# A change to a kernel

A Trainium2 kernel in raw Bass. Each change is traced through the code before it is run; then its result is given, and at the end why.

## The inputs

From the reference program:

~~~python
D_MODEL = 1024
BATCH = 1
SEQ = 512
DEPTH = 1
PLE_DIM = 256
HEAD_DIM = 64
FOX_HEADS = 8
SB_HEADS = 8
FOX_WIDTH = FOX_HEADS * HEAD_DIM
SB_WIDTH = SB_HEADS * HEAD_DIM
D_FF = 2816
Q_BLOCK = 128
EPS = 1e-6
FORGET_BIAS_INIT = 2.0
IN_SIZES = (FOX_WIDTH, FOX_WIDTH, FOX_WIDTH, FOX_HEADS, SB_WIDTH, SB_WIDTH, SB_WIDTH, D_MODEL, D_MODEL)
IN_WIDTH = 3 * FOX_WIDTH + FOX_HEADS + 3 * SB_WIDTH + 2 * D_MODEL
HY_WIDTH = 512
HY_ORDER = 2
SHORT_CONV = 3
FILTER_EMB = 33
FILTER_HIDDEN = 64
DECAY_TARGET = 1e-2
FAST_DECAY = 0.3
SLOW_DECAY = 1.5
MIN_DECAY = math.log(DECAY_TARGET) / SLOW_DECAY
MAX_DECAY = math.log(DECAY_TARGET) / FAST_DECAY
MLA_HEADS = 8
QK_NOPE = 64
QK_ROPE = 32
QK_DIM = QK_NOPE + QK_ROPE
V_DIM = 64
Q_LORA = 384
KV_LORA = 256
ATTN_WIDTH = MLA_HEADS * V_DIM
ROPE_THETA = 10000.0
IN_COLS = 4 * HY_WIDTH + Q_LORA + KV_LORA + QK_ROPE + ATTN_WIDTH + 2 * D_MODEL
_drawn_inputs = setup_inputs
def setup_inputs(seed=0):
    out = dict(first_inputs(seed))
    for name, value in second_inputs(seed + 1).items():
        if name != "x":
            out[name + "_2"] = value
    return out
def setup_inputs(seed=0):
    import zlib
    import numpy as np
    out = dict(_drawn_inputs(seed))
    spreads = {}
    factors = {'ffn1_norm': 2.677,
     'forget_bias': 33.728,
     'q_norm': 7.198,
     'k_norm': 7.061,
     'ffn2_norm': 3.365,
     'ple_norm': 26.434,
     'g_norm_2': 8.0,
     'b_gate_2': 21.549,
     'b_short_2': 8.0,
     'b_f1_2': 8.0,
     'freq_1_2': 8.0,
     'b_f2_2': 8.0,
     'freq_2_2': 8.0,
     'hy_bias_2': 3.904,
     'g_cq_2': 64.0,
     'w_uq_2': 2.817,
     'g_ckv_2': 64.0,
     'g_qn_2': 64.0,
     'g_kn_2': 64.0}
    for name, (base, spread) in spreads.items():
        noise = np.random.default_rng([zlib.crc32(name.encode()), seed]).standard_normal(out[name].shape)
        drawn = base * np.exp(spread * noise) if base else spread * noise
        out[name] = __import__('jax').numpy.asarray(drawn.astype(out[name].dtype))
    for name, factor in factors.items():
        out[name] = (out[name] * factor).astype(out[name].dtype)
    return out
~~~

## The kernel

This version passes the check below. Parts that the changes do not touch are left out, as marked.

~~~python
from contextlib import ExitStack
import math
import numpy as np
import concourse.bass as bass
from concourse import mybir
F32 = mybir.dt.float32
F32R = mybir.dt.float32r
ACT = mybir.ActivationFunctionType
ALU = mybir.AluOpType
AXX = mybir.AxisListType.X
P = 128
D = 1024
T = 512
DT = D // P
TT = T // P
DFF = 2816
FH = DFF // P // 2
HEADS = 8
HD = 64
# ... lines 20 to 24 left out
QKD = 96
WIDTH = {"k": 1024, "d": FH * P, "p": 10 * P, "q": 5 * P}
# ... lines 27 to 33 stand in the diff
    ("ffn2_down1", 8, "d"), ("ple", 8, "p"), ("spectra1_rest", 3, "k"),
    ("mla_cq", 3, "k"), ("mla_ckv", 2, "k"), ("mla_kr", 1, "k"), ("mla_z", 3, "k"),
# ... lines 36 to 39 left out
BASE, RUNS = {}, []
# ... lines 41 to 43 left out
    BASE[_name] = _u
# ... lines 45 to 63 left out
AREA_COLS = 1280
def build(nc, wk, wd, wp, wq, x_in, p_in, vec_in, constf_in, constr_in, rope_in, decay_in, pos_in,
          wf1_in, wf2_in, wf3_in, hyb_in, out, hidden_dram, spec_dram, x_dram):
    ctx = ExitStack()
    def sem(name):
        return ctx.enter_context(nc.semaphore(name))
    with ctx:
        def keep(name, shape, dt=F32):
            return ctx.enter_context(nc.sbuf_tensor(name, shape, dt))
        h_hi = keep("h_hi", [P, DT, T], F32R)
        h_lo = keep("h_lo", [P, DT, T], F32R)
# ... lines 75 to 77 left out
        arena0 = nc.sbuf_base - 109 * 1024
        xT = keep("xT", [P, DT, T])
        raw = [keep(f"raw{s}", [P, FH * P]) for s in range(2)]
        vec = keep("vec", [P, VEC_COLS])
        constf = keep("constf", [P, 4, P])
# ... lines 83 to 89 stand in the diff
        ident, block_ones, ones, before = (constf[:, i, :] for i in range(4))
        ident_r, neg_tri, neg_ones, mask_qk, mask_kq = (constr[:, i, :] for i in range(5))
        head_sq = [square, sumsq]
        first_square = [square, std]
        def at(kib, name, shape, dt=F32):
            return nc.alloc_sbuf_tensor_at(name, shape, dt, offset=arena0 + int(kib * 1024))
# ... lines 96 to 102 left out
        ya_hi = at(0, "ya_hi", [P, 4, T], F32R)
        ya_lo = at(8, "ya_lo", [P, 4, T], F32R)
        yb_hi = at(16, "yb_hi", [P, 4, T], F32R)
        yb_lo = at(24, "yb_lo", [P, 4, T], F32R)
        prob_odd = at(16, "prob_odd", [P, TT, T])
        fk_lo = at(24, "fk_lo", [P, HEADS, T], F32R)
        fq_both = at(40, "fq_both", [P, HEADS, T], F32R)
        fq_hi = at(56, "fq_hi", [P, HEADS, T], F32R)
# ... lines 111 to 116 stand in the diff
        sk_both = at(64, "sk_both", [P, HEADS, T], F32R)
        v32s = at(80, "v32s", [P, TT, T])
# ... lines 119 to 121 left out
        weight = [at(103, "weight", [P, AREA_COLS]), scratch[:, 3 * T:3 * T + AREA_COLS]]
        merged_hi = at(32, "merged_hi", [P, DT, T], F32R)
        merged_lo = at(48, "merged_lo", [P, DT, T], F32R)
        gate = [at(64 + 4 * i, f"gate{i}", [P, 2, T]) for i in range(2)]
# ... lines 126 to 171 left out
        def bank(b, n=512):
            return psum[:, 512 * b:512 * b + n]
# ... lines 174 to 177 left out
        lo_ready = sem("lo_ready")
        unit_done = sem("unit_done")
# ... lines 180 to 213 left out
        def split_hi(act, u, k=0):
            s, w = u % 2, WIDTH[class_of[u]]
            act.wait_ge(landed[s], 16 * (u // 2 + 1) + k * 8)
            if not (isinstance(k, int) and u < 2):
                act.wait_ge(unit_done, u - 1 + k)
            act.activation(whi[s][:, 0:w], raw[s][:, 0:w], ACT.Copy).then_inc(hi_ready, 1)
        def split_hi_to(act, u):
            while next_hi[0] < min(u, UNITS):
                split_hi(act, next_hi[0])
                next_hi[0] += 1
        def products(pe, dst, terms, start=True, stop=True, **kw):
            n = len(terms)
            for i, (s_hi, s_lo, m_hi, m_lo) in enumerate(terms):
                pe.matmul(dst, s_hi, m_hi, start=start and i == 0, stop=False, **kw)
                pe.matmul(dst, s_hi, m_lo, start=False, stop=False, **kw)
                last = pe.matmul(dst, s_lo, m_hi, start=False, stop=stop and i == n - 1, **kw)
            return last
        def linear_piece(pe, dst, u, m_hi, m_lo, first, n, of):
            for c, (a, b) in enumerate(weight_chunks(u, first, n), first):
                last = products(pe, dst, [(a, b, m_hi[:, c, :], m_lo[:, c, :])], start=c == 0, stop=c == of - 1)
            if first + n == of:
                last.then_inc(unit_done, 1)
# ... lines 236 to 239 left out
        def linear(pe, dst, u, m_hi, m_lo, n, first=0, chunk_ready=None, ready_base=0, signal=True):
            for c, (a, b) in enumerate(weight_chunks(u, first, n)):
                if chunk_ready is not None:
                    pe.wait_ge(chunk_ready, ready_base + c + 1)
# ... lines 244 to 249 stand in the diff
                pe.wait_ge(chunk_ready, 2 * j + 2)
            for t, b in enumerate(banks):
# ... lines 252 to 255 left out
                last = products(pe, bank(b), terms, start=j == 0, stop=j == of - 1)
            last.then_inc(unit_done, 1)
        x_landed = [sem(f"x_landed{i}") for i in range(4)]
        x_stored = sem("x_stored")
        vec_landed = sem("vec_landed")
        const_landed = sem("const_landed")
        constr_landed = sem("constr_landed")
        constr_ready = sem("constr_ready")
        x_updated = sem("x_updated")
        squared = sem("squared")
        summed = sem("summed")
# ... lines 267 to 344 left out
        def update_loop(dve, base, banks, scale, squares, gain=None):
# ... lines 346 to 363 left out
            signals = [sem(f"ffn_{s}") for s in ("gate", "sigmoid", "silu", "scaled", "mid", "mid_hi", "mid_ready")]
# ... lines 365 to 473 left out
        other = (slice(HD, P), slice(0, HD))
        class FoxAttention:
# ... lines 476 to 481 left out
            def tensor_scores(self, pe, h):
                for t in range(TT):
# ... lines 484 to 486 left out
                    rows = slice(t * P, (t + 1) * P)
# ... lines 488 to 491 left out
            def tensor_turn(self, pe, h, s):
# ... lines 493 to 499 left out
                for t in range(s, TT):
                    last = pe.transpose(psum[:, 512 * (4 + s % 2) + t * P:512 * (4 + s % 2) + (t + 1) * P],
# ... lines 502 to 557 left out
            def copy_transpose(self, act, h, s):
# ... lines 559 to 563 left out
                src, dst = psum[:, 512 * (4 + s % 2) + a:512 * (5 + s % 2)], probT[s % 2][:, a:T]
                act.activation(dst, src, ACT.Copy).then_inc((self.copied0, self.copied1)[s % 2], 1)
            def scalar_outputs(self, act, h):
                for s in range(TT):
# ... lines 568 to 573 stand in the diff
                rows = main[h % 2]
                act.activation(ya_hi[rows, h // 2, :], bank(6)[rows, :], ACT.Copy).then_inc(self.out_hi, 1)
# ... lines 576 to 600 left out
            def vector_outputs(self, dve, h):
                rows = main[h % 2]
                dve.wait_ge(self.out_hi, h + 1)
                dve.tensor_tensor(ya_lo[rows, h // 2, :], bank(6)[rows, :],
                                  ya_hi[rows, h // 2, :].bitcast(F32), ALU.subtract).then_inc(self.out, 1)
        fox = FoxAttention()
        class FoxProjections:
            def __init__(self):
                (self.sq, self.sum, self.std, self.rstd, self.f32, self.hi, self.ready, self.cleared, self.forget,
# ... lines 610 to 619 stand in the diff
                        elif j:
                            pe.wait_ge(filters.spec, 6 if j == 1 else 8)
                        linear(pe, bank(j % 4), u, h_hi, h_lo, DT, chunk_ready=norm.ready if j == 0 else None,
                               ready_base=norm.base)
                    if j:
                        pe.wait_ge(self.sq, j)
                        if j > 2:
# ... lines 627 to 635 stand in the diff
                                    bank_ready={4: (self.std, 7), 5: (self.std, 8), 6: (self.forget, 1)} if j == 0 else {})
            def scalar(self, act):
                act.wait_ge(constr_landed, 16)
# ... lines 639 to 645 stand in the diff
                            act.wait_ge(self.sum, j - 1)
                        act.activation(head_sq[j % 2][:, :], bank(j % 4), ACT.Square).then_inc(self.sq, 1)
# ... lines 648 to 651 left out
                    if j:
# ... lines 653 to 659 left out
                        act.activation(rstd[:, :], std[:, :], ACT.Exp, scale=-0.5).then_inc(self.rstd, 1)
                        act.wait_ge(self.f32, i + 1)
# ... lines 662 to 685 stand in the diff
                any_finite = constf.rearrange("p a t -> p (a t)")
                for h in range(HEADS):
                    rows = other[h % 2]
                    row = vec[rows, VEC["head_row"] + h:VEC["head_row"] + h + 1]
                    dve.tensor_scalar(fq_hi[rows, h, :], any_finite[rows, :], 0.0, row, ALU.mult,
                                      ALU.add).then_inc(self.cleared, 1)
                dve.tensor_scalar(small[:, 31:32], col("q_norm"), HD ** -0.5, None, ALU.mult).then_inc(self.cleared, 1)
                for i in range(8):
# ... lines 694 to 696 left out
                    if i == 4:
                        dve.wait_ge(filters.stored, 64)
# ... lines 699 to 704 left out
                    for e in range(2):
                        h = 2 * (i % 4) + e
                        lo = fq_both[other[e], h, :] if i < 4 else fk_lo[main[e], h, :]
                        dve.tensor_tensor(lo, src[main[e], :], whole[main[e], h, :].bitcast(F32),
                                          ALU.subtract).then_inc(self.ready, 1)
                    for e in range(2):
                        h = 2 * (i % 4) + e
# ... lines 712 to 721 stand in the diff
                dve.memset(prob[:, 1, :], 1.0).then_inc(self.forget, 1)
# ... lines 723 to 728 stand in the diff
                for rows in (slice(32, 64), slice(96, 128)):
# ... lines 730 to 739 stand in the diff
                self.hi, self.ready, self.v = (sem(f"stick_{x}") for x in ("hi", "qk_ready", "v"))
            def tensor_unit(self, pe, j, first=0, n=DT):
                u = BASE["sb_q"] + j
                if first == 0:
                    pe.wait_ge(lo_ready, u + 1)
                    pe.wait_ge(*((fox.exped, TT * (HEADS - 1) + j + 1) if j < 4 else (self.ready, 4 * (j - 3))))
                linear_piece(pe, bank(j % 4), u, h_hi, h_lo, first, n, DT)
            def tensor(self, pe):
                for j in range(2, 8):
                    self.tensor_unit(pe, j)
                for j in range(4):
                    pe.wait_ge(fox.out, HEADS)
                    pe.wait_ge(lo_ready, BASE["sb_v"] + j + 1)
                    linear_by_token(pe, (4, 5, 6, 7), BASE["sb_v"] + j, j, 4, h_hi, h_lo,
                                    bank_ready={7: (merge1.seven_read, 9)} if j == 0 else {})
                    if j == 0:
                        pe.wait_ge(self.ready, 24)
                        stick.tensor_z(pe, 0)
            def scalar(self, act):
                for j in range(8):
# ... lines 760 to 765 stand in the diff
                                act.activation(sq_hi[rows, 2 * j + e, :], bank(j)[main[e], :], ACT.Copy,
                                               scale=HD ** -0.5).then_inc(self.hi, 1)
                        else:
                            act.activation(sk_both[main[e], 2 * (j - 4) + e, :], bank(j % 4)[main[e], :],
                                           ACT.Copy).then_inc(self.hi, 1)
                    if j == 2:
                        act.preload_act_table(ACT.Sigmoid)
                    if 2 <= j < 6:
                        merge1.scalar_sigmoid(act, 2 * j - 4)
                        merge1.scalar_sigmoid(act, 2 * j - 3)
                split_hi_to(act, BASE["sb_v"] + 3)
                stick.scalar_softplus(act, 0)
                split_hi_to(act, BASE["sb_v"] + 4)
                act.wait_ge(unit_done, BASE["sb_v"] + 4)
                for t in range(TT):
                    act.activation(v32s[:, t, :], bank(4 + t), ACT.Copy).then_inc(self.v, 1)
# ... lines 782 to 799 left out
        stickp = StickProjections()
        class StickBreaking:
            def __init__(self):
                (self.z, self.az, self.e, self.l, self.sp, self.masked, self.hi, self.ready, self.sums, self.weight,
                 self.outputs, self.out_hi, self.out) = (
                    sem(f"stick_{x}") for x in ("z", "abs", "exp", "ln", "softplus", "masked", "sp_hi", "sp_ready",
# ... lines 806 to 811 left out
            def tensor_z(self, pe, h):
                if h >= 2:
                    pe.wait_ge(self.weight, h - 1)
                for s in range(TT):
                    keys = slice(s * P, (s + 1) * P)
                    for q in (sq_hi, sq_lo):
                        last = pe.matmul(self.zone(h, s), sk_both[:, h, keys], q[:, h, s * P:T],
                                         start=s != 3 and q is sq_hi, stop=q is sq_lo, skip_group_check=True)
                last.then_inc(self.z, 1)
            def tensor_sums(self, pe, h):
                pe.wait_ge(self.ready, h + 1)
                for s in range(TT):
                    for j in range(s, TT):
                        tri = neg_tri if j == s else neg_ones
                        for sp in (sp_hi, sp_lo):
                            pe.matmul(self.zone(h, s, (j - s) * P), tri, sp[:, AREA[j]:AREA[j] + T - j * P],
                                      start=False, stop=False, skip_group_check=True)
                    last = pe.matmul(self.zone(h, s, 0, P), ident_r, mask_kq, start=False, stop=True,
                                     skip_group_check=True)
# ... lines 831 to 857 stand in the diff
                    act.preload_act_table_set("natural_log_exp_and_others")
                act.wait_ge(self.z, h + 1)
                if h >= 2:
                    act.wait_ge(self.ready, h - 1)
                act.activation(buf[:, :], self.whole(h), ACT.Abs).then_inc(self.az, 1)
                act.wait_ge(self.az, h + 1)
                act.activation(buf[:, :], buf[:, :], ACT.Exp, scale=-1.0).then_inc(self.e, 1)
                act.wait_ge(self.e, h + 1)
                act.activation(buf[:, :], buf[:, :], ACT.Ln, bias=1.0).then_inc(self.l, 1)
            def scalar_weight(self, act, h):
                act.wait_ge(self.sums, h + 1)
                if h >= 2:
                    act.wait_ge(self.outputs, h - 1)
                act.activation(weight[h % 2][:, :], self.whole(h), ACT.Exp).then_inc(self.weight, 1)
# ... lines 872 to 898 stand in the diff
                    dve.wait_ge(self.sp, h + 1)
# ... lines 900 to 905 stand in the diff
                    dve.tensor_copy(sp_hi[:, :], buf[:, :]).then_inc(self.hi, 1)
# ... lines 907 to 913 left out
        stick = StickBreaking()
        class SplitMerge:
            signals = [sem(f"merge_{x}") for x in ("gate", "part", "sum", "hi", "ready")]
            def __init__(self, n):
                self.gate, self.part, self.sum, self.hi, self.ready = SplitMerge.signals
# ... lines 919 to 930 stand in the diff
                    if p >= 2:
                        pe.wait_ge(self.part, self.parts + DT + 2 * p - 2)
                    else:
# ... lines 934 to 941 stand in the diff
                        self.wait_other(pe, p)
                    for g in range(2):
                        linear(pe, bank(side + 2 + g), u, yb_hi, yb_lo, 4, first=4 * g, signal=g == 1)
                for b in range(DT):
                    pe.wait_ge(lo_ready, self.out_base + b + 1)
                    if b < 2:
                        pe.wait_ge(self.gate, self.gates + 2 * DT - 2)
                    else:
                        pe.wait_ge(x_updated, self.x_base + b - 1)
                    linear(pe, bank(b % 2), self.out_base + b, merged_hi, merged_lo, DT,
                           chunk_ready=self.ready if b == 0 else None, ready_base=self.sums)
            def scalar(self, act):
                for p in range(4):
                    for g in range(2):
                        b = 2 * p + g
# ... lines 957 to 963 stand in the diff
                        self.load(act, p - 1)
                    split_hi_to(act, self.base + 3 * p + 5)
                self.load(act, 3)
                split_hi_to(act, self.out_base + DT)
            def load(self, act, p):
                act.wait_ge(self.sum, self.sums + 2 * p + 2)
                act.dma_start(xT[:, 2 * p:2 * p + 2, :], x_dram[:, 2 * p:2 * p + 2, :]).then_inc(x_landed[p], 16)
            def vector_merge(self, dve):
                for p in range(4):
                    dve.wait_ge(unit_done, self.base + 3 * p + 3)
                    dve.wait_ge(self.gate, self.gates + DT + 2 * p + 2)
                    for g in range(2):
                        dve.tensor_tensor(gated[:, g, :], gate[p % 2][:, g, :], bank(4 * (p % 2) + 2 + g),
                                          ALU.mult).then_inc(self.part, 1)
                    for g in range(2):
                        b = 2 * p + g
                        n = self.sums + b + 1
                        dve.wait_ge(self.part, self.parts + DT + b + 1)
                        dve.tensor_tensor(sum32[:, :], gated[:, g, :], xT[:, b, :], ALU.add).then_inc(self.sum, 1)
# ... lines 983 to 993 left out
                    update_x(dve, self.out_base + b, b, 0, b % 2, 1.0, squares, next_gain)
# ... lines 995 to 1005 stand in the diff
                    pe.wait_ge(lo_ready, u + 1)
                    pe.wait_ge(self.seven_read, b + 1)
                linear_piece(pe, bank(7), u, h_hi, h_lo, first, n, DT)
            def vector_gate(self, dve, b):
                dve.wait_ge(unit_done, BASE["gate1"] + b + 1)
                if b == 0:
                    dve.wait_ge(x_stored, 16)
                dve.tensor_copy(xT[:, b, :], bank(7)).then_inc(self.seven_read, 1)
# ... lines 1014 to 1034 stand in the diff
        norm_ffn2 = LateNorm(xT, DT, "ffn2_norm", SUMS["ffn2"], DT)
        ffn2 = FeedForward(2, norm_ffn2, XS["ffn2_0"], "ple_norm")
        class LayerEmbedding:
            def __init__(self, norm, x_base):
                self.norm, self.x_base, self.base = norm, x_base, BASE["ple"]
                self.landed, self.hi, self.p_ready, self.gate, self.sig, self.add = (
                    sem(f"ple_{x}") for x in ("landed", "p_hi", "p_ready", "gate", "sigmoid", "add"))
            def tensor(self, pe):
                def tile(b, k, first=False):
                    pe.wait_ge(lo_ready, self.base + b + 1 + k)
                    pe.wait_ge(x_updated, self.x_base + b - 1 + k)
                    linear(pe, bank(b % 2), self.base + b, h_hi, h_lo, DT, signal=False,
                           chunk_ready=self.norm.ready if first else None, ready_base=self.norm.base)
# ... lines 1048 to 1099 left out
        class LatentAttention:
# ... lines 1101 to 1113 left out
            def unit(self, h):
                return BASE["mla_qk"] + h - 2 if h >= 2 else BASE[("mla_first", "mla_second")[h]]
# ... lines 1116 to 1123 left out
            def tensor_latents(self, pe):
                u = BASE["mla_cq"]
                for j in range(6):
# ... lines 1127 to 1131 left out
                    if j == 3:
                        for c in range(3):
                            pe.wait_ge(self.square, c + 1)
                            last = pe.matmul(bank(7), ones, lat_sq[c][:, :], start=c == 0, stop=c == 2)
                        last.then_inc(self.total, 1)
                for c in range(3, 5):
                    pe.wait_ge(self.square, c + 1)
                    last = pe.matmul(bank(6), ones, lat_sq[c][:, :], start=c == 3, stop=c == 4)
# ... lines 1140 to 1142 left out
            def tensor_z(self, pe, j):
                pe.wait_ge(lo_ready, self.unit_z(j) + 1)
                pe.wait_ge(self.f32, j + 1)
                linear(pe, bank(j), self.unit_z(j), h_hi, h_lo, DT)
# ... lines 1147 to 1163 left out
            def tensor_v(self, pe, first):
# ... lines 1165 to 1169 left out
                for t in range(first, first + 2):
# ... lines 1171 to 1174 left out
                    last = products(pe, bank(6 + t % 2), terms)
# ... lines 1176 to 1183 left out
            def tensor_query_sum(self, pe, h):
                pe.wait_ge(self.sq, 2 * h + 2)
                pe.wait_ge(self.k_factor, 2 * h + 1)
                for t in range(TT):
                    last = pe.matmul(psum[:, 1024 + t:1025 + t], sq_q[0:QKD, t * P:(t + 1) * P], ones[0:QKD, 0:1],
                                     start=t == 0, stop=t == 3, skip_group_check=True)
                last.then_inc(self.sum, 1)
            def tensor_scores(self, pe, h, t):
# ... lines 1192 to 1201 left out
                rows, i = slice(t * P, (t + 1) * P), h % 2
                products(pe, bank(4 + t % 2), [(mq_hi[:, i, rows], mq_lo[:, i, rows], mk_hi[:, i, :],
                                                mk_lo[:, i, :])]).then_inc(self.scores, 1)
            def tensor_turn(self, pe, h, s):
# ... lines 1206 to 1212 left out
                for t in range(TT):
                    last = pe.transpose(psum[:, 512 * (6 + s % 2) + t * P:512 * (6 + s % 2) + (t + 1) * P],
# ... lines 1215 to 1490 left out
            def vector_y(self, dve, h):
                p, rows = h // 2, slice(HD * (h % 2), HD * (h % 2) + HD)
# ... lines 1493 to 1577 left out
        class Filters:
            TILES = [(0, 0), (0, 1), (1, 2), (1, 3), (0, 2), (0, 3), (1, 0), (1, 1)]
            BANKS = [(6, 7), (4, 5), (6, 1), (2, 3)]
# ... lines 1581 to 1585 left out
            def unit(self, o, m):
                return BASE[f"spectra{o}"] if m == 0 else BASE[f"spectra{o}_rest"] + m - 1
# ... lines 1588 to 1611 left out
            def tensor_tile(self, pe, o, i):
# ... lines 1613 to 1619 left out
                side, t = self.TILES[i]
                pe.matmul(bank(4 + n % 2), hid[1][:, t * P:(t + 1) * P], wf3[:, side * T:(side + 1) * T],
                          start=True, stop=True).then_inc(self.tile, 1)
            def tensor_unit(self, pe, o, m):
# ... lines 1624 to 1627 left out
                for odd in range(2):
                    for c, (w_hi, w_lo) in enumerate(weight_chunks(u, 4 * odd, 4)):
# ... lines 1630 to 1632 left out
                        last = products(pe, bank(self.BANKS[m][odd]), [(w_hi, w_lo, kf_hi[:, i, :], kf_lo[:, i, :])],
# ... lines 1634 to 1711 left out
        filters = Filters()
        def long_unit(i, z):
            return BASE[f"long{i // 2}"] + (1, 7)[i % 2] + z
        class HyenaInputs:
# ... lines 1716 to 1738 left out
            def tensor(self, pe):
                for i in range(8):
# ... lines 1741 to 1748 left out
                    for t in range(TT):
                        last = pe.transpose(psum[:, 512 * (4 + i % 2) + t * P:512 * (4 + i % 2) + (t + 1) * P],
# ... lines 1751 to 1810 left out
        class LongConvolution:
# ... lines 1812 to 1876 left out
            def tensor_back(self, pe, j):
# ... lines 1878 to 1881 left out
                for t in range(4):
                    if j == 0 and t == 2:
                        pe.wait_ge(merge2.part, merge2.parts + 4 * o + 2)
                    if o == 0:
# ... lines 1886 to 1888 left out
                        last = products(pe, bank(4 * o + t), terms, start=j == 0, stop=j == 1)
                    else:
                        for odd in range(2):
# ... lines 1892 to 1895 left out
                            last = products(pe, bank(4 * o + t)[:, a:a + 256], terms, start=j == 0 and odd == 0,
# ... lines 1897 to 1915 left out
            def scalar(self, act):
                o, base, here, there = self.o, BASE[f"long{self.o}"], 4 * self.o, self.forth(1)
# ... lines 1918 to 1962 left out
            def vector(self, dve):
# ... lines 1964 to 2003 left out
                for j in range(5):
                    if j < 4:
                        dve.wait_ge(*((self.back, 3 * o + j + 1) if j < 3 else (unit_done, self.unit_back(1) + 1)))
# ... lines 2007 to 2013 left out
                    if j:
                        dve.wait_ge(self.out_hi, 4 * o + j)
                        dve.tensor_tensor(yb_lo[:, j - 1, :], stage32[(j - 1) % 2][:, :],
                                          yb_hi[:, j - 1, :].bitcast(F32), ALU.subtract).then_inc(self.out, 1)
                dve.wait_ge(self.out, 4 * o + 4)
        long0, long1 = LongConvolution(0), LongConvolution(1)
        class SecondMerge(SplitMerge):
            def __init__(self):
# ... lines 2022 to 2027 stand in the diff
            def unit_part(self, p):
                return BASE[f"long{p // 2}"] + (5, 11)[p % 2]
            def tensor_gate(self, pe, b, at_bank):
                u = self.unit_gate(b)
                pe.wait_ge(lo_ready, u + 1)
                linear(pe, bank(at_bank), u, h_hi, h_lo, DT)
            def tensor_part(self, pe, p, first_bank, after_gates=False):
                u = self.unit_part(p)
                pe.wait_ge(lo_ready, u + 1)
                pe.wait_ge(mla.ready, 4)
                for g in range(2):
                    if after_gates:
                        pe.wait_ge(self.gate, self.gates + 2 * p + g + 1)
                    linear(pe, bank(first_bank + g), u, ya_hi, ya_lo, 4, first=4 * g, signal=g == 1)
            def scalar_gate(self, act, b, at_bank):
                act.wait_ge(unit_done, self.unit_gate(b) + 1)
                if b == 0:
                    act.wait_ge(x_stored, 32)
                act.activation(xT[:, b, :], bank(at_bank), ACT.Sigmoid, **self.bias(2 * b)).then_inc(self.gate, 1)
            def wait_gate_banks(self, pe, p):
                if p == 0:
                    pe.wait_ge(self.part, self.parts + DT)
# ... lines 2050 to 2060 left out
        stored = sem("stored")
# ... lines 2062 to 2184 left out
def _feature_units(w):
    kk, n = w.shape
    return w.reshape(kk // P, P, n // P, P).transpose(2, 1, 0, 3).reshape(n // P, P, kk)
def _token_units(w):
    kk, n = w.shape
    return w.reshape(kk // 256, 2, P, n).transpose(0, 2, 1, 3).reshape(kk // 256, P, 2 * n)
# ... lines 2191 to 2203 left out
    before = (i[:, None] < i[None, :]).astype(np.float32)
# ... lines 2205 to 2240 left out
def kernel(**inputs):
# ... lines 2242 to 2252 left out
        for half in range(2):
# ... lines 2254 to 2257 left out
    fq, fk, fv, fl, sq, sk, sv, gf, gs = [w1[:, a:b] for a, b in zip(
        [0, 512, 1024, 1536, 1544, 2056, 2568, 3080, 4104], [512, 1024, 1536, 1544, 2056, 2568, 3080, 4104, 5128])]
    flp = np.zeros((D, P), np.float32)
# ... lines 2261 to 2277 left out
    wq = np.concatenate([_feature_units(uq.reshape(384, D)), _feature_units(uk.reshape(256, D))], 2)
    uv = np.ascontiguousarray(ukv[:, :, 64:128]).reshape(256, 512)
    x2u, zu = _feature_units(hy[:, 2 * T:]), _feature_units(zh)
    gau = _feature_units(ga)
    wau = pairs(g["w_attn_out_2"][0])
    longs = [a[i:i + 1] for o in (0, 1) for a, i in (
        (gau, 4 * o), (fwd_units, 0), (x2u, 2 * o), (zu, 2 * o), (fwd_units, 1), (gau, 4 * o + 1), (wau, 2 * o),
        (inv_units, 0), (x2u, 2 * o + 1), (zu, 2 * o + 1), (gau, 4 * o + 2), (gau, 4 * o + 3), (wau, 2 * o + 1),
# ... lines 2286 to 2292 stand in the diff
        _feature_units(cq), _feature_units(ckv), _feature_units(krp), _feature_units(za), _token_units(uv),
        _feature_units(hy[:, :2 * T]), *longs,
        ends(gh, g["w_hy_out_2"][0]), _feature_units(g["w_out_2"][0]),
# ... lines 2296 to 2298 left out
    wp = np.concatenate([_feature_units(g["w_ple_gate"][0]), _feature_units(g["w_ple_proj"][0])], 2)
# ... lines 2300 to 2340 left out
~~~

## The check

Each version is built for the chip and then run in the instruction-level simulator with its race detector on. The run must end, and the outputs must be finite and agree with the reference within bounds. A version can fail by a data race, a semaphore race, a deadlock, NaN or inf, wrong values, a read of memory that it has not written, or a refusal by the build. The simulator fills memory that was never written with NaN and refuses most reads of bytes that still belong to an earlier tile.

## Change 1, to the kernel above

~~~diff
--- before.py
+++ after.py
@@ -27,7 +27,7 @@
 SEGMENTS = [
     ("ffn1_up0", 22, "k"), ("ffn1_down0", 8, "d"), ("spectra0", 1, "k"), ("ffn1_up1", 22, "k"),
     ("ffn1_down1", 8, "d"), ("spectra0_rest", 3, "k"),
-    ("fox_q", 4, "k"), ("fox_k", 4, "k"), ("fox_f", 1, "k"), ("fox_v", 4, "k"),
+    ("fox_q", 4, "k"), ("fox_f", 1, "k"), ("fox_k", 4, "k"), ("fox_v", 4, "k"),
     ("gate1", 8, "k"), ("sb_q", 4, "k"), ("sb_k", 4, "k"), ("sb_v", 4, "k"), ("part1", 4, "k"), ("merge1", 12, "k"),
     ("out1", 8, "k"),
     ("ffn2_up0", 22, "k"), ("ffn2_down0", 8, "d"), ("spectra1", 1, "k"), ("ffn2_up1", 22, "k"),
@@ -83,7 +83,6 @@
         constr = keep("constr", [P, 5, P], F32R)
         zsilu = nc.alloc_sbuf_tensor_at("zsilu", [P, T], F32, offset=nc.sbuf_base - 5 * P * 4)[:, :]
         scratch = keep("scratch", [P, 6 * T])
-        forgets = nc.alloc_sbuf_tensor_at("forgets", [P, T], F32R, offset=nc.sbuf_base - 6 * T * 4)
         sumsq, square, std, rstd, *stage32 = (scratch[:, i * T:(i + 1) * T] for i in range(6))
         small = keep("small", [P, 96])
         psum = ctx.enter_context(nc.psum_tensor("psum", [P, 8 * 512], F32))
@@ -111,6 +110,7 @@
         fk_hi = at(72, "fk_hi", [P, HEADS, T], F32R)
         v32 = at(88, "v32", [P, TT, T])
         prob = at(96, "prob", [P, TT, T])
+        forgets = at(100, "forgets", [P, T], F32R)
         probT = [at(104 + 2 * i, f"probT{i}", [P, T]) for i in range(2)]
         sq_hi = at(32, "sq_hi", [P, HEADS, T], F32R)
         sq_lo = at(48, "sq_lo", [P, HEADS, T], F32R)
@@ -244,6 +244,7 @@
                 last = products(pe, dst, [(a, b, m_hi[:, c, :], m_lo[:, c, :])], start=c == 0, stop=c == n - 1)
             if signal:
                 last.then_inc(unit_done, 1)
+            return last
         def linear_by_token(pe, banks, u, j, of, s_hi, s_lo, chunk_ready=None, bank_ready={}):
             s = u % 2
             if chunk_ready is not None:
@@ -568,6 +569,10 @@
                     self.copy_transpose(act, h, s)
                     if s and h + 1 < HEADS:
                         self.scalar_exp(act, h + 1, s - 1)
+                    if s == 1 and h + 1 == HEADS:
+                        split_hi_to(act, BASE["sb_q"] + 3)
+                    if s == 3 and h + 1 == HEADS:
+                        split_hi_to(act, BASE["sb_q"] + 4)
                 if h + 1 < HEADS:
                     self.scalar_exp(act, h + 1, TT - 1)
                 act.wait_ge(self.summed, TT * (h + 1))
@@ -610,10 +615,16 @@
                  self.softplus, self.v) = (
                     sem(f"fox_{x}") for x in ("square", "head_sum", "std", "rstd", "f32", "hi", "qk_ready", "constants",
                                               "forget", "softplus", "v"))
+            def unit(self, j):
+                return BASE["fox_q"] + j if j < 4 else BASE["fox_k"] + j - 4
             def tensor(self, pe, norm):
                 for j in range(9):
+                    if j == 4:
+                        u = BASE["fox_f"]
+                        pe.wait_ge(lo_ready, u + 1)
+                        linear(pe, bank(6), u, h_hi, h_lo, DT)
                     if j < 8:
-                        u = BASE["fox_q"] + j
+                        u = self.unit(j)
                         pe.wait_ge(lo_ready, u + 1)
                         if j >= 4:
                             pe.wait_ge(self.f32, j - 3)
@@ -627,9 +638,6 @@
                             pe.wait_ge(self.std, j - 2)
                         pe.matmul(bank(4 + (j - 1) % 2), block_ones, head_sq[(j - 1) % 2][:, :], start=True,
                                   stop=True).then_inc(self.sum, 1)
-                u = BASE["fox_f"]
-                pe.wait_ge(lo_ready, u + 1)
-                linear(pe, bank(6), u, h_hi, h_lo, DT)
                 for j in range(4):
                     pe.wait_ge(lo_ready, BASE["fox_v"] + j + 1)
                     linear_by_token(pe, (4, 5, 7, 6), BASE["fox_v"] + j, j, 4, h_hi, h_lo,
@@ -639,7 +647,7 @@
                 act.activation(constr[:, :, :], constr32[:, :, :], ACT.Copy).then_inc(constr_ready, 1)
                 for j in range(9):
                     if j < 8:
-                        u = BASE["fox_q"] + j
+                        u = self.unit(j)
                         split_hi_to(act, u + 2)
                         act.wait_ge(unit_done, u + 1)
                         if j >= 2:
@@ -662,24 +670,27 @@
                         src, dst = stage32[i % 2], fq_both if i < 4 else fk_hi
                         for e in range(2):
                             act.activation(dst[main[e], 2 * (i % 4) + e, :], src[main[e], :], ACT.Copy).then_inc(self.hi, 1)
-                u = BASE["fox_f"]
-                split_hi_to(act, u + 3)
+                        if i == 3:
+                            split_hi_to(act, BASE["fox_k"] + 2)
+                        if i == 4:
+                            self.scalar_softplus(act)
+                act.wait_ge(self.forget, 7)
+                act.wait_ge(filters.stored, 64)
+                for h in range(1, HEADS, 2):
+                    act.activation(fk_lo[other[1], h, :], forgets[other[1], :], ACT.Copy).then_inc(self.softplus, 1)
+                split_hi_to(act, BASE["fox_v"] + 4)
+                split_hi_to(act, BASE["fox_v"] + 5)
+                act.wait_ge(unit_done, BASE["fox_v"] + 4)
+                for t, b in ((0, 4), (1, 5), (3, 6)):
+                    act.activation(v32[:, t, :], bank(b), ACT.Copy).then_inc(self.v, 1)
+                split_hi_to(act, BASE["fox_v"] + 6)
+            def scalar_softplus(self, act):
                 act.wait_ge(self.forget, 1)
                 act.activation(prob[:, 1, :], prob[:, 0, :], ACT.Abs).then_inc(self.softplus, 1)
                 act.wait_ge(self.softplus, 1)
                 act.activation(prob[:, 2, :], prob[:, 1, :], ACT.Exp, scale=-1.0).then_inc(self.softplus, 1)
                 act.wait_ge(self.softplus, 2)
                 act.activation(prob[:, 3, :], prob[:, 2, :], ACT.Ln, bias=1.0).then_inc(self.softplus, 1)
-                split_hi_to(act, BASE["fox_v"] + 3)
-                act.wait_ge(self.forget, 7)
-                act.wait_ge(filters.stored, 64)
-                for h in range(1, HEADS, 2):
-                    act.activation(fk_lo[other[1], h, :], forgets[other[1], :], ACT.Copy).then_inc(self.softplus, 1)
-                split_hi_to(act, BASE["fox_v"] + 5)
-                act.wait_ge(unit_done, BASE["fox_v"] + 4)
-                for t, b in ((0, 4), (1, 5), (3, 6)):
-                    act.activation(v32[:, t, :], bank(b), ACT.Copy).then_inc(self.v, 1)
-                split_hi_to(act, BASE["fox_v"] + 6)
             def vector(self, dve):
                 dve.wait_ge(const_landed, 16)
                 dve.wait_ge(unit_done, BASE["fox_q"])
@@ -712,10 +723,21 @@
                         again = fq_hi[main[e], h, :] if i < 4 else fk_hi[other[e], h, :]
                         dve.tensor_copy(again, whole[main[e], h, :].bitcast(F32)).then_inc(self.ready, 1)
                     dve.wait_ge(self.ready, 4 * i + 4)
+                    if i == 3:
+                        self.vector_logits(dve)
+                    elif i == 5:
+                        self.vector_sums(dve)
+                    elif i == 6:
+                        self.vector_split_sums(dve)
+                for h in range(0, HEADS, 2):
+                    dve.tensor_copy(fk_lo[other[0], h, :], forgets[other[0], :].bitcast(F32)).then_inc(self.forget, 1)
+                dve.wait_ge(unit_done, BASE["fox_v"] + 4)
+                dve.tensor_copy(v32[:, 2, :], bank(7)).then_inc(merge1.seven_read, 1)
+            def vector_logits(self, dve):
                 dve.wait_ge(unit_done, BASE["fox_f"] + 1)
                 dve.wait_ge(constr_ready, 1)
                 dve.tensor_scalar(prob[:, 0, :], bank(6), col("forget_bias"), None, ALU.add).then_inc(self.forget, 1)
-                dve.wait_ge(self.forget, 1)
+            def vector_sums(self, dve):
                 dve.wait_ge(self.softplus, 3)
                 dve.scalar_tensor_tensor(probT[0][:, :], prob[:, 0, :], 0.0, prob[:, 3, :], ALU.min,
                                          ALU.subtract).then_inc(self.forget, 1)
@@ -723,6 +745,7 @@
                 dve.wait_ge(self.forget, 3)
                 dve.tensor_tensor_scan(probT[1][:, :], prob[:, 1, :], probT[0][:, :], 0.0, ALU.mult,
                                        ALU.add).then_inc(self.forget, 1)
+            def vector_split_sums(self, dve):
                 dve.wait_ge(self.forget, 4)
                 dve.tensor_scalar(forgets[:, :], probT[1][:, :], -1.0, None, ALU.mult).then_inc(self.forget, 1)
                 dve.wait_ge(self.forget, 5)
@@ -730,10 +753,6 @@
                     dve.scalar_tensor_tensor(forgets[rows, :], probT[1][rows, :], -1.0, forgets[rows, :].bitcast(F32),
                                              ALU.mult, ALU.subtract).then_inc(self.forget, 1)
                 dve.wait_ge(self.forget, 7)
-                for h in range(0, HEADS, 2):
-                    dve.tensor_copy(fk_lo[other[0], h, :], forgets[other[0], :].bitcast(F32)).then_inc(self.forget, 1)
-                dve.wait_ge(unit_done, BASE["fox_v"] + 4)
-                dve.tensor_copy(v32[:, 2, :], bank(7)).then_inc(merge1.seven_read, 1)
         foxp = FoxProjections()
         class StickProjections:
             def __init__(self):
@@ -760,6 +779,7 @@
                     u = BASE["sb_q"] + j
                     split_hi_to(act, u + 2)
                     act.wait_ge(unit_done, u + 1)
+                    split_hi_to(act, u + 3)
                     for e in range(2):
                         if j < 4:
                             for rows in (main[e], other[e]):
@@ -831,27 +851,32 @@
                 last.then_inc(self.sums, 1)
             def tensor_outputs(self, pe, h):
                 pe.wait_ge(self.weight, h + 1)
-                if h >= 2:
-                    pe.wait_ge(self.out, h - 1)
+                if h:
+                    pe.wait_ge(self.out, h)
+                else:
+                    pe.wait_ge(stickp.v, TT)
+                    pe.wait_ge(merge1.part, 2)
                 for s in range(TT):
-                    last = pe.matmul(psum[:, 512 * (6 + h % 2) + s * P:512 * (7 + h % 2)],
-                                     v32s[:, s, (h // 2) * P:(h // 2 + 1) * P],
+                    last = pe.matmul(psum[:, 512 * 6 + s * P:512 * 7], v32s[:, s, (h // 2) * P:(h // 2 + 1) * P],
                                      weight[h % 2][:, AREA[s]:AREA[s] + T - s * P], start=s == 0, stop=s == TT - 1)
                 last.then_inc(self.outputs, 1)
             def tensor(self, pe):
+                self.tensor_sums(pe, 0)
+                pe.wait_ge(stickp.v, 2)
+                self.tensor_z(pe, 1)
                 pe.wait_ge(stickp.v, TT)
-                for h in range(HEADS):
+                merge1.tensor_part(pe, 0, 7)
+                merge1.tensor_part(pe, 1, 6)
+                for h in range(1, HEADS):
                     if h + 1 < HEADS:
                         self.tensor_z(pe, h + 1)
+                        merge1.tensor_part(pe, h + 1, 7)
+                    else:
+                        merge1.tensor_first_gate(pe, 0)
                     self.tensor_sums(pe, h)
-                    if h:
-                        self.tensor_outputs(pe, h - 1)
-                merge1.tensor_part(pe, 0, 0)
+                    self.tensor_outputs(pe, h - 1)
+                merge1.tensor_first_gate(pe, DT // 2)
                 self.tensor_outputs(pe, HEADS - 1)
-                merge1.tensor_part(pe, 1, 4)
-                pe.wait_ge(self.out, HEADS)
-                merge1.tensor_part(pe, 2, 6)
-                merge1.tensor_part(pe, 3, 2)
             def scalar_softplus(self, act, h):
                 buf = soft[h % 2]
                 if h == 0:
@@ -872,27 +897,30 @@
             def scalar_output(self, act, h):
                 act.wait_ge(self.outputs, h + 1)
                 rows = slice(HD * (h % 2), HD * (h % 2) + HD)
-                act.activation(yb_hi[rows, h // 2, :], bank(6 + h % 2)[rows, :], ACT.Copy).then_inc(self.out_hi, 1)
+                act.activation(yb_hi[rows, h // 2, :], bank(6)[rows, :], ACT.Copy).then_inc(self.out_hi, 1)
             def scalar(self, act):
-                for h in range(HEADS):
-                    if h:
-                        self.scalar_softplus(act, h)
-                    if h:
+                self.scalar_weight(act, 0)
+                for h in range(1, HEADS):
+                    self.scalar_softplus(act, h)
+                    if h >= 2:
                         self.scalar_weight(act, h - 1)
-                    if h >= 2:
                         self.scalar_output(act, h - 2)
+                    if h % 2:
+                        split_hi_to(act, BASE["part1"] + (h + 5) // 2)
                 self.scalar_weight(act, HEADS - 1)
                 self.scalar_output(act, HEADS - 2)
+                split_hi_to(act, BASE["merge1"] + 3)
                 self.scalar_output(act, HEADS - 1)
-                split_hi_to(act, BASE["part1"] + 5)
             def vector_output(self, dve, h):
                 dve.wait_ge(self.out_hi, h + 1)
                 rows = slice(HD * (h % 2), HD * (h % 2) + HD)
-                dve.tensor_tensor(yb_lo[rows, h // 2, :], bank(6 + h % 2)[rows, :],
+                dve.tensor_tensor(yb_lo[rows, h // 2, :], bank(6)[rows, :],
                                   yb_hi[rows, h // 2, :].bitcast(F32), ALU.subtract).then_inc(self.out, 1)
             def vector(self, dve):
                 for h in range(HEADS):
                     buf = soft[h % 2]
+                    if h:
+                        merge1.vector_part(dve, 0 if h == 1 else h, 7)
                     dve.wait_ge(self.l, h + 1)
                     dve.scalar_tensor_tensor(buf[:, :], self.whole(h), 0.0, buf[:, :], ALU.max,
                                              ALU.add).then_inc(self.sp, 1)
@@ -900,6 +928,8 @@
                     for s in range(TT):
                         diagonal = buf[:, AREA[s]:AREA[s] + P]
                         dve.tensor_tensor(diagonal, diagonal, before, ALU.mult).then_inc(self.masked, 1)
+                    if h == 1:
+                        merge1.vector_part(dve, 1, 6)
                     dve.wait_ge(self.masked, 4 * h + 4)
                     if h:
                         dve.wait_ge(self.sums, h)
@@ -919,12 +949,6 @@
                 self.gates, self.parts, self.sums = 2 * DT * n, 2 * DT * n, DT * n
                 self.base, self.out_base = BASE[f"merge{n + 1}"], BASE[f"out{n + 1}"]
                 self.x_base, self.landed = XS[f"out{n + 1}"], 32 + 16 * n
-            def vector_part(self, dve, p, first_bank):
-                dve.wait_ge(unit_done, self.unit_part(p) + 1)
-                for g in range(2):
-                    b = 2 * p + g
-                    dve.wait_ge(self.gate, self.gates + b + 1)
-                    dve.tensor_tensor(xT[:, b, :], xT[:, b, :], bank(first_bank + g), ALU.mult).then_inc(self.part, 1)
             def tensor(self, pe):
                 for p in range(4):
                     side = 4 * (p % 2)
@@ -934,8 +958,9 @@
                         self.wait_gate_banks(pe, p)
                     for g in range(2):
                         u = self.base + 3 * p + g
-                        pe.wait_ge(lo_ready, u + 1)
-                        linear(pe, bank(side + g), u, h_hi, h_lo, DT)
+                        if self.gate_bank(p, g) == side + g:
+                            pe.wait_ge(lo_ready, u + 1)
+                            linear(pe, bank(side + g), u, h_hi, h_lo, DT)
                     u = self.base + 3 * p + 2
                     pe.wait_ge(lo_ready, u + 1)
                     if p < 2:
@@ -957,7 +982,7 @@
                         act.wait_ge(unit_done, self.base + 3 * p + g + 1)
                         if p >= 2:
                             act.wait_ge(self.part, self.parts + DT + b - 3)
-                        act.activation(gate[p % 2][:, g, :], bank(4 * (p % 2) + g), ACT.Sigmoid,
+                        act.activation(gate[p % 2][:, g, :], bank(self.gate_bank(p, g)), ACT.Sigmoid,
                                        **self.bias(2 * b + 1)).then_inc(self.gate, 1)
                         split_hi_to(act, self.base + 3 * p + g + 3)
                     if p:
@@ -995,11 +1020,11 @@
         class FirstMerge(SplitMerge):
             def __init__(self):
                 SplitMerge.__init__(self, 0)
-                self.seven_read = sem("merge_bank_seven_read")
+                self.seven_read, self.half = sem("merge_bank_seven_read"), sem("merge_half_part")
             def bias(self, i):
                 return {}
-            def unit_part(self, p):
-                return BASE["part1"] + p
+            def gate_bank(self, p, g):
+                return 4 * (p % 2) + g if p or g else 7
             def tensor_gate(self, pe, b, first, n):
                 u = BASE["gate1"] + b
                 if first == 0:
@@ -1014,21 +1039,32 @@
             def scalar_sigmoid(self, act, b):
                 act.wait_ge(self.seven_read, b + 2)
                 act.activation(xT[:, b, :], xT[:, b, :], ACT.Sigmoid).then_inc(self.gate, 1)
-            def tensor_part(self, pe, p, first_bank):
-                u = self.unit_part(p)
-                pe.wait_ge(lo_ready, u + 1)
-                pe.wait_ge(fox.out, HEADS)
-                for g in range(2):
-                    linear(pe, bank(first_bank + g), u, ya_hi, ya_lo, 4, first=4 * g, signal=g == 1)
+            def tensor_part(self, pe, b, at_bank):
+                u, g = BASE["part1"] + b // 2, b % 2
+                if g == 0:
+                    pe.wait_ge(lo_ready, u + 1)
+                if b >= 2:
+                    pe.wait_ge(self.part, b if b > 2 else 1)
+                else:
+                    pe.wait_ge(fox.out, HEADS)
+                last = linear(pe, bank(at_bank), u, ya_hi, ya_lo, 4, first=4 * g, signal=False)
+                last.then_inc(*((unit_done, 1) if g else (self.half, 1)))
+            def vector_part(self, dve, b, at_bank):
+                dve.wait_ge(*((unit_done, BASE["part1"] + b // 2 + 1) if b % 2 else (self.half, b // 2 + 1)))
+                dve.wait_ge(self.gate, b + 1)
+                dve.tensor_tensor(xT[:, b, :], xT[:, b, :], bank(at_bank), ALU.mult).then_inc(self.part, 1)
+            def tensor_first_gate(self, pe, first):
+                if first == 0:
+                    pe.wait_ge(lo_ready, self.base + 1)
+                    pe.wait_ge(self.part, DT)
+                linear_piece(pe, bank(7), self.base, h_hi, h_lo, first, DT // 2, DT)
             def wait_gate_banks(self, pe, p):
-                pe.wait_ge(self.part, self.parts + (2, 6)[p])
+                pe.wait_ge(stick.weight, HEADS - 1 + p)
             def wait_other(self, pe, p):
-                if p == 0:
-                    pe.wait_ge(self.part, self.parts + DT)
-                    pe.wait_ge(stick.out, HEADS)
+                pe.wait_ge(stick.out, HEADS)
+                if p:
+                    pe.wait_ge(self.gate, self.gates + DT + 1)
             def vector(self, dve):
-                for p, b in enumerate((0, 4, 6, 2)):
-                    self.vector_part(dve, p, b)
                 self.vector_merge(dve)
                 self.vector_update(dve, True, "ffn2_norm")
         merge1 = FirstMerge()
@@ -2022,6 +2058,14 @@
                 SplitMerge.__init__(self, 1)
             def bias(self, i):
                 return {"bias": col("b_gate", i)}
+            def gate_bank(self, p, g):
+                return 4 * (p % 2) + g
+            def vector_part(self, dve, p, first_bank):
+                dve.wait_ge(unit_done, self.unit_part(p) + 1)
+                for g in range(2):
+                    b = 2 * p + g
+                    dve.wait_ge(self.gate, self.gates + b + 1)
+                    dve.tensor_tensor(xT[:, b, :], xT[:, b, :], bank(first_bank + g), ALU.mult).then_inc(self.part, 1)
             def unit_gate(self, b):
                 long = BASE[f"long{b // 4}"]
                 return (BASE[f"fill{b // 4}"], long + 4, long + 9, long + 10)[b % 4]
@@ -2286,7 +2330,7 @@
         (inv_units, 1))]
     wk = np.concatenate([
         ks[0][0], spectra[0:1], ks[0][1], spectra[1:4],
-        _feature_units(fq), _feature_units(fk), _feature_units(flp), _token_units(fv),
+        _feature_units(fq), _feature_units(flp), _feature_units(fk), _token_units(fv),
         _feature_units(gf), _feature_units(sq), _feature_units(sk), _token_units(sv), pairs(g["w_branch_fox"][0]),
         ends(gs, g["w_branch_sb"][0]), _feature_units(g["w_out"][0]),
         ks[1][0], spectra[0:1], ks[1][1], spectra[1:4],
~~~

### Trace

**Step 1. The hunks in order.**
- `SEGMENTS` and `wk`: the `fox_f` unit moves between `fox_q` and `fox_k`.
- `forgets` moves from `scratch` to arena 100 KiB, inside `prob` (96 to 104).
- `linear` returns its last matmul.
- Fox `scalar_outputs`: two new `split_hi_to` calls in the last head.
- `FoxProjections`: new `unit(j)`; `fox_f` runs at j == 4 in bank 6; the softplus work is spread over i == 3 to 6.
- `StickProjections.scalar`: one extra split per j.
- `StickBreaking`: outputs use only bank 6; parts are interleaved on banks 7 and 6; new waits on `stickp.v`, `out`, `part`.
- `SplitMerge`/`FirstMerge`/`SecondMerge`: `gate_bank`, `half`, `tensor_first_gate`, per-b `vector_part`.

**Step 2. Unit order.** Let B = `BASE["fox_q"]`. Units are q = B..B+3, f = B+4, k = B+5..B+8, v = B+9..B+12. `unit(j)` gives B+3 for j=3 and B+5 for j=4. PE issues f at the top of j == 4, so `unit_done` counts in unit order. The weights are concatenated fq, flp, fk, fv, matching the segments.

**Step 3. Can the splits lock?** `split_hi(u)` waits `unit_done >= u-1`. Scalar j=3 splits through B+5, needing unit B+3. Scalar j=4 splits through B+7; B+6 needs f done. PE reaches f after the j=3 tail, which waits `sq` 3, signalled at scalar j=2, and f's split came at j=2. No cycle. `split_hi_to(BASE["fox_k"] + 2)` is B+7, already reached. At j=7 splitting reaches B+10. `split_hi_to(fox_v+4)` then waits for unit B+10, which PE can run once B+9 and B+10 are split; B+10 needs only B+8. That closes.

**Step 4. Bank 6 for f.** The filters' last writes use bank 6 as well. PE has waited `filters.spec` 8 at j=2, so the bank was read. Its reader is `vector_logits`, and the token product still has `6: (self.forget, 1)`. Closed.

**Step 5. The `forget` and `softplus` counts.** Logits give forget 1 (after i=3). Scalar at i=4 waits 1 and makes softplus 1, 2, 3. Vector at i=5 waits softplus 3, gives 2 and 3 (memset), waits 3 and scans to 4. At i=6 come 5, then 6 and 7. Scalar at i=4 needs f32 5 and forget 1, both from vector work no later than i=4; vector at i=5 needs softplus 3 from scalar i=4. No circular wait. The memset of `prob[:, 1, :]` comes after softplus 3, so the Exp that read it is complete.

**Step 6. Do `forgets` bytes overlap live data?** 100..102 KiB is `prob[:, 2, :]`. It is read by Ln, signalled by softplus 3, before `forgets` is written at forget 5. Later the first head's exp rewrites `prob[:, 2, :]`. Its scores need `fk_lo`, whose copies read `forgets`; whether the wait covers all eight copies lies in left-out lines. All even-head copies precede the vector's v32 copy.

**Step 7. Earlier write of `prob[:, 0, :]`.** At i=3 it precedes `dve.wait_ge(filters.stored, 64)` at i == 4; before it followed. Is a spectra staging buffer at 96..98 KiB? The filter allocations are left out, so this stays open. Slots 1 to 3 are written after f32 5, and probT at i=5; both follow that wait if f32 is signalled after it.

**Step 8. Last fox head.** `split_hi_to(sb_q+3)` at s == 1 needs sb_q unit 0 complete; s == 3 needs unit 1. PE runs these inside the fox loop, since `StickProjections.tensor` begins at 2, and they wait `exped` 29 and 30, signalled early. Their exact placement between turns is left out. In `StickProjections.scalar`, `split_hi_to(u+3)` needs unit u, just waited for.

**Step 9. Start of the stick phase.** PE: sums(0), `v >= 2`, z(1). Head 1's zone must avoid banks 0 to 2 and the old output banks 6 and 7, so banks 3 to 5; v32s copies from banks 4 and 5 are v 1 and 2. Bank 3 held the last key unit, covered by `self.ready, 24` (16 query halves plus 8 key halves). Then `v >= TT` frees 6 and 7 for parts 1 and 0.
Scalar: weight(0) waits sums 1, which needs stick ready 1 from vector h=0, fed by softplus(0). Then softplus(1) needs z(1), issued before any part. Its split to part1+3 supplies part unit 2, after parts 0 and 1 finish; those wait `fox.out` and `lo_ready` for their unit. Closed.

**Step 10. First, middle and last trips.** Vector h=1: part(0) waits `half` 1, then l 2, part(1) waits `unit_done`. PE h=1: z(2) waits weight 1, part(2) waits `part` 1 so bank 7 is read, sums(1) waits ready 2, outputs(0) waits `part` 2 so bank 6 is read.
PE h=2: z(3) waits weight 2; part(3) waits part 3; sums(2); outputs(1) waits out 1. Scalar h=2 does softplus(2), weight(1), output(0), none waiting on outputs(1). Vector's output(0) belongs in h=2; its call is left out. Scalar h=3 splits part1+3 after unit part1+1, finished at PE h=2.
PE h=5: part(6) needs unit part1+3, split at scalar h=3. PE h=7: first gate needs merge1+0, split at scalar h=5, and part 8, given at vector h=7 start from PE h=6's part(7). Scalar h=7 splits merge1+1 after part unit 3. The split to merge1+3 waits unit merge1+0, whose second piece precedes outputs(7). PE does not need output(7) for that piece. No cycle.

**Step 11. Semaphore order.** Each of `half`, `part` and `unit_done` is raised by a single engine in order. Odd parts raise `unit_done`, even parts `half`, so four units give four counts.

**Step 12. The merge.** p=0 waits weight 7: zone 0 (head 6) is read. g=0 is skipped since `gate_bank(0,0)` is 7; g=1 writes bank 1. `wait_other` waits out 8, implying weight 8, so bank 3 is free. p=1 waits weight 8 for banks 4 and 5; sides 6 and 7 wait out 8 and `gates + DT + 1`, the sigmoid read of bank 7. p=2 and 3 keep their waits. Scalar reads `gate_bank`. `gate[0]` overlays `sk_both` at 64 KiB; z(7) precedes merge1+0 on PE, and the PSUM page of the Trainium skill says matmuls complete in program order. Closed.

**Step 13. Names.** `unit_part` leaves `FirstMerge`; its only base-class user, `vector_part`, moved to `SecondMerge`, which defines both. `gate_bank` exists in both. Matmul, DVE and ACT operands keep legal memories, and bank 6 slices keep their size.

**Step 14. Weighing.** No printed line shows a fault. The riskiest new access is bank 7 shared by parts and the first gate, closed by `pe.wait_ge(self.part, b if b > 2 else 1)` and `pe.wait_ge(self.part, DT)`. Residual risk sits in the early `prob[:, 0, :]` write and the hidden placement of sb_q units. The forecast is a pass, with a race or deadlock as the alternatives.

Verdict before the run: it passes the check (chance of passing: 77 in 100).

### Result

The version passed the check. It also gave the right result on a Trainium2 chip.

## Why change 1 passed

A near version failed with a data race:

~~~text
RaceCondition: Single-core race (core 0)
WRITE(forgets_50) without proper synchronization with prior op READ(scratch) which is PE instruction #1916, but this WRITE is only synchronized with PE instructions through #1915.
Prior Instruction I-6940 :  PE Matmult wait:S[fox_std]>=6 out=[dt.float32@psum_set+2560:[[4096, 128], [1, 512]]] in=[dt.float32@scratch_set:[[3072, 128], [1, 512]], dt.float32@constf_set+128:[[512, 128], [1, 128]]] start_tensor_calc=True stop_tensor_calc=True tile_size=(128, 128) tile_position=(0, 0)  update:S[fox_head_sum]++1
[cut]
~~~

From that version to this one:

~~~diff
--- before.py
+++ after.py
@@ -84,5 +84,4 @@
         zsilu = nc.alloc_sbuf_tensor_at("zsilu", [P, T], F32, offset=nc.sbuf_base - 5 * P * 4)[:, :]
         scratch = keep("scratch", [P, 6 * T])
-        forgets = nc.alloc_sbuf_tensor_at("forgets", [P, T], F32R, offset=nc.sbuf_base - 6 * T * 4)
         sumsq, square, std, rstd, *stage32 = (scratch[:, i * T:(i + 1) * T] for i in range(6))
         small = keep("small", [P, 96])
@@ -112,4 +111,5 @@
         v32 = at(88, "v32", [P, TT, T])
         prob = at(96, "prob", [P, TT, T])
+        forgets = at(100, "forgets", [P, T], F32R)
         probT = [at(104 + 2 * i, f"probT{i}", [P, T]) for i in range(2)]
         sq_hi = at(32, "sq_hi", [P, HEADS, T], F32R)
~~~

The place where the near version broke is `forgets`. The change moves its first write from after the vector loop to `vector_split_sums` at i == 6, one head pair early.

In the near version `forgets` sat at `nc.sbuf_base - 6 * T * 4`, the first 2 KiB of `scratch`, which is `sumsq` and so `head_sq[1]`. The message names a PE read at scratch offset 0 that waits `fox_std` 6 and writes offset 2560, bank 5. That is the head sum at j == 8: `head_sq[(j - 1) % 2]`, `pe.wait_ge(self.std, j - 2)`. The vector engine at i == 6 was ordered only through PE #1915; the read is #1916. The kernel before the change kept this address safe because the write followed the whole loop; the i = 7 pass likely depends on that eighth sum (lines left out).

`forgets = at(100, ...)` puts it on `prob[:, 2, :]`. Its last earlier reader is the Ln that raises `softplus` to 3, and `dve.wait_ge(self.softplus, 3)` at i == 5 precedes the write at i == 6.

The rule, from the message: a write needs a semaphore path from every earlier reader of those bytes on another engine.

The trace in hindsight. The forecast was right. Step 6 decided it together with step 5: Ln reads `prob[:, 2, :]`, signals softplus 3, and the vector engine waits for that before `forgets` is written. Step 6 never asked what the early write would have met at the old address, so the reason for the move is missing, and step 14 ranked bank 7 as riskier.
One sentence of step 4 is wrong: by `BANKS`, the last filter unit writes banks 2 and 3, and bank 6 is last written by the unit before it. The wait for `filters.spec` 8 covers both.
The pass settles, for the simulator, step 7's early `prob[:, 0, :]` write, step 8's placement of the sb_q units and step 6's wait over the eight `fk_lo` copies. These rested on left-out lines, as did the output(0) call in step 10; the zone banks in step 9 were inferred.

To carry over. When a write is moved earlier in a pipelined loop, list the readers of its bytes under every alias, including the next iteration's reads on other engines, and find the wait that covers the last one.
